# A change to a kernel

A Trainium2 kernel in raw Bass. Each change is traced through the code before it is run; then its result is given, and at the end why.

## The inputs

From the reference program:

~~~python
D_MODEL = 1024
BATCH = 1
SEQ = 256
DEPTH = 2
CHUNK = 64
Q_BLOCK = 128
N_A_LAYERS = DEPTH // 2
N_B_LAYERS = DEPTH - N_A_LAYERS
SSM_GROUP = 16
SSM_GROUPS = D_MODEL // SSM_GROUP
SSM_STATE = 64
DT_MIN = 0.001
DT_MAX = 0.1
N_HEADS = 16
QK_NOPE_DIM = 64
QK_ROPE_DIM = 32
V_HEAD_DIM = 64
Q_LORA_RANK = 256
KV_LORA_RANK = 256
ROPE_THETA = 10000.0
ATTN_SCALE = 1.0 / math.sqrt(QK_NOPE_DIM + QK_ROPE_DIM)
D_FF = ((8 * D_MODEL + 3 * 256 - 1) // (3 * 256)) * 256
EPS = 1e-6
DEPTH_2 = 1
N_META = 16
BLOCK_Q = 128
META_PAD = BLOCK_Q - N_META
ATTN_HEADS = 8
HEAD_DIM = 64
ATTN_WIDTH = ATTN_HEADS * HEAD_DIM
CONV_GROUPS = 8
CONV_WIDTH = 512
CONV_K = 3
D_FF_2 = 2816
NORM_EPS = 1e-6
IN_SPLITS = (ATTN_WIDTH, ATTN_WIDTH, ATTN_WIDTH, ATTN_HEADS,
             CONV_WIDTH, CONV_WIDTH, CONV_WIDTH, D_MODEL, D_MODEL)
IN_COLS = ATTN_WIDTH * 3 + ATTN_HEADS + CONV_WIDTH * 3 + D_MODEL * 2
_drawn_inputs = setup_inputs
def setup_inputs(seed=0):
    out = dict(first_inputs(seed))
    for name, value in second_inputs(seed + 1).items():
        if name != "x":
            out[name + "_2"] = value
    return out
def setup_inputs(seed=0):
    import zlib
    import numpy as np
    out = dict(_drawn_inputs(seed))
    spreads = {}
    factors = {'norm1_g': 8.0,
     'norm2_g': 4.294,
     's5_lam_re': 200.0,
     's5_log_dt': 2.708,
     's5_b_re': 3.537,
     's5_b_im': 3.44,
     's5_c_re': 3.438,
     's5_c_im': 3.49,
     's5_b_glu': 8.0,
     'kv_ada_b': 6.524,
     'kv_norm_g': 8.0,
     'kv_a_norm_g': 8.0,
     'k_nope_norm_g': 8.0,
     'k_rope_norm_g': 8.0,
     'mla_q_norm_g': 8.0,
     'mla_q_nope_norm_g': 8.0,
     'mla_q_rope_norm_g': 8.0,
     'b_forget_2': 95.088,
     'g_ffn2_post_2': 16.714,
     'meta_tokens_2': 6.545,
     'g_ffn1_pre_2': 8.0,
     'g_ffn1_post_2': 8.0,
     'g_mix_pre_2': 4.634,
     'g_mix_post_2': 7.512,
     'g_ffn2_pre_2': 3.071}
    for name, (base, spread) in spreads.items():
        noise = np.random.default_rng([zlib.crc32(name.encode()), seed]).standard_normal(out[name].shape)
        drawn = base * np.exp(spread * noise) if base else spread * noise
        out[name] = __import__('jax').numpy.asarray(drawn.astype(out[name].dtype))
    for name, factor in factors.items():
        out[name] = (out[name] * factor).astype(out[name].dtype)
    return out
~~~

## The kernel

This version passes the check below. Parts that the changes do not touch are left out, as marked.

~~~python
import math
import numpy as np
import concourse.bass as bass
from concourse import mybir
from contextlib import ExitStack
D = 1024
SEQ = 256
NMETA = 16
TALL = SEQ + NMETA
F = 2816
P = 128
KT = D // P
FT = F // P
EPS = 1e-6
HEADS1, NOPE, ROPE, VDIM = 16, 64, 32, 64
QK1 = NOPE + ROPE
HEADS2, DH2 = 8, 64
GROUPS, GCH, NST = 64, 16, 64
PAIRS = GROUPS // 2
CW = 512
CHUNK = 4
NCH = SEQ // CHUNK
# ... lines 23 to 39 left out
ADA_FRONT = 10
ADA_FFN0 = (10, 11, 24, 25, 26, 27, 12, 13, 14, 15)
# ... lines 42 to 58 stand in the diff
    half = (r[:, None] < 64) & (r[None, :] >= 64)
    c[:, C_MASK:C_MASK + P] = np.where(half, NEG, 0.0)
    c[:, C_MASK + 2 * P:C_MASK + 3 * P] = np.where(half, NEG, 0.0)
    c[:, C_T:C_T + NCH] = CHUNK * np.arange(NCH)
# ... lines 63 to 69 stand in the diff
    c[0:P:32, C_SEL] = 1.0
    return c
VROWS = [("ada_b", 96), ("kv_ada_b", 16), ("norm1_g", 16), ("norm2_g", 16), ("s5_d", 8), ("s5_b_glu", 8),
         ("kv_norm_g", 8), ("kv_a_norm_g", 2), ("mla_q_norm_g", 2), ("g_ffn1_pre_2", 8), ("g_ffn1_post_2", 8),
         ("g_mix_pre_2", 8), ("g_mix_post_2", 8), ("g_ffn2_pre_2", 8), ("g_ffn2_post_2", 8), ("conv_w_2", 12)]
VAT, _n = {}, 0
# ... lines 76 to 83 stand in the diff
    MUL, ADD, SUB = ALU.mult, ALU.add, ALU.subtract
    ctx = ExitStack()
    with ctx:
        def sb(name, shape, dt=fp32):
# ... lines 88 to 91 left out
        SQ = sb("SQ", [P, KT, TALL])
        CN = sb("CN", [P, C_END])
        VEC = sb("VEC", [P, 256])
        VROW = sb("VROW", [P, 2, P])
        MOD = sb("MOD", [P, 112])
# ... lines 97 to 113 left out
        PARTS = sb("PARTS", [P, ARENA_F], f32r)
        PS = ctx.enter_context(nc.psum_tensor("PS", [P, 8, 512], fp32))
        def arena(at, *shape, area=ARENA):
            n = 1
            for s in shape:
                n *= s
            v = area[:, at:at + n]
            if len(shape) == 2:
                v = v.rearrange("p (a b) -> p a b", b=shape[1])
            if len(shape) == 3:
                v = v.rearrange("p (a b c) -> p a b c", b=shape[1], c=shape[2])
# ... lines 125 to 131 stand in the diff
        CRAW, _ = arena(3 * 2 * KT * P, 2, KT, P)
        BRAW, at = arena(S5_AT, 2, PAIRS, GCH)
        BTMP, at = arena(at, 2, PAIRS, GCH)
        CTF, at = arena(LAYER_AT, CHUNK * 2, KT * P)
        KW_AT = at
        KWF, at = arena(KW_AT, CHUNK, KT * P)
        BDK, at = arena(KW_AT, 2, 2 * PAIRS * 32)
        CSET, _ = arena(KW_AT + 2 * KT * P, 4, PAIRS, GCH)
        CIM, _ = arena(LAYER_AT + 6 * KT * P, 2, PAIRS, GCH)
        COS, at = arena(at, 4, KT, NCH)
        SIN, at = arena(at, 4, KT, NCH)
        RMUL, at = arena(at, PAIRS, NCH)
        CTMP, _ = arena(at - 3 * 4 * KT * NCH, 4, PAIRS, GCH)
        WORK, at = arena(at, 4, 512)
        BPOW, _ = arena(at - 4 * 512, 4, PAIRS, GCH)
        LAM, at = arena(at, 8, PAIRS)
        POW, at = arena(at, 2 * CHUNK, PAIRS)
        WPOW, at = arena(at, 2 * CHUNK, PAIRS)
        PTMP, at = arena(at, 4, 64)
        R4, at = arena(at, 2, PAIRS)
        ROWS_AT = ARENA_F - 2 * 512
        assert at <= ROWS_AT, at
        ROWS, _ = arena(ROWS_AT, 2, 512)
        LROW = H[:, :, :].rearrange("p a b -> p (a b)").rearrange("p (a b) -> p a b", b=P)
        BD = SQ[:, :, :].rearrange("p a b -> p (a b)")[:, 0:2 * PAIRS * 32].rearrange("p (i k c) -> p i k c", i=2, c=32)
        CRE = SG[:, :, :, :].rearrange("p a b c -> p (a b c)")[:, 0:2 * PAIRS * GCH].rearrange("p (i k c) -> p i k c", i=2, c=GCH)
        WORK0, _ = arena(S5_AT, 4, 512)
        CT4, BT4 = ([[t[:, 2 * k + i, :].rearrange("p (k c) -> p k c", c=P) for i in range(2)] for k in range(CHUNK)]
                    for t in (CTF, BTF))
        KW4 = [KWF[:, d, :].rearrange("p (k c) -> p k c", c=P) for d in range(CHUNK)]
        WORK2, _ = arena(2 * KT * 256, 8, 512)
# ... lines 163 to 170 stand in the diff
        OAL, at = arena(at, KT, SEQ, area=PARTS)
        CKV, at = arena(at, 2, SEQ)
        QA, at = arena(at, 2, SEQ)
        KR, at = arena(at, 3, SEQ)
        COSQ, at = arena(at, SEQ)
        SINQ, at = arena(at, SEQ)
        SQH, at = arena(at, 2, 2 * SEQ)
        ROT, at = arena(at, 2 * SEQ)
        SM1, at = arena(at, 3, 3 * P)
        PT1, at = arena(at, 2, 3 * P)
        POSF, at = arena(at, 2, SEQ)
        assert at <= ROWS_AT
        POSI, at = arena(at, SEQ)
        assert at <= ROWS_AT
        POSI = POSI.bitcast(i32)
        YB, at = arena(LAYER_AT, KT, TALL)
        MIX_AT = at
        HIDH, at = arena(at, FT, TALL, area=PARTS)
        HIDL, at = arena(at, FT, TALL, area=PARTS)
        AD_AT = ROWS_AT - 2 * KT * 256
        assert at <= AD_AT
        ADW, _ = arena(AD_AT - 4 * 512, 3, 4, 512)
        assert at <= AD_AT - 4 * 512
        OUTT, _ = arena(AD_AT, 2, D)
# ... lines 195 to 197 left out
        at = MIX_AT
        Q2, at = arena(at, 4, SEQ)
        K2, at = arena(at, 4, TALL)
        V2, at = arena(at, 3, HEADS2 * DH2)
        CB, at = arena(at, 4, SEQ)
        CC, at = arena(at, 4, TCONV)
        CU, at = arena(at, 4, TCONV)
        GAT, at = arena(at, 2 * KT, SEQ)
        FROW, at = arena(at, 6, TALL)
        FQ, at = arena(at, 2, HEADS2)
        FB, at = arena(at, HEADS2, 416)
        SM2, at = arena(at, 3, 416)
        PT2, at = arena(at, 2, 640)
        CBH, at = arena(at, 4, SEQ, area=PARTS)
        CBL, at = arena(at, 4, SEQ, area=PARTS)
        assert at <= ARENA_F, at
        O2H, _ = arena(LAYER_AT, 4, SEQ, area=PARTS)
        O2L, _ = arena(LAYER_AT + 4 * SEQ, 4, SEQ, area=PARTS)
        CONV_OUT = [PS[:, b, c:c + SEQ] for b, c in ((7, 0), (7, SEQ), (5, 0), (5, SEQ), (6, 0), (6, SEQ), (7, 0), (7, SEQ))]
# ... lines 217 to 223 stand in the diff
            return VEC[:, VAT[name] + m:VAT[name] + m + 1]
        def w_view(name, *lead):
            w = A[name]
            for l in lead:
                w = w[l]
            return w.rearrange("(k p) c -> p k c", p=P)
        UNITS = []
        AT = {}
        def stream(label, view, kts, c0, c1, width):
            AT[label] = len(UNITS)
            for c in range(c0, c1, width):
                UNITS.append((view[:, kts[0]:kts[1], c:min(c + width, c1)], kts[1] - kts[0], min(width, c1 - c)))
# ... lines 236 to 243 left out
        stream("ada_front", ADA0, (0, KT), 0, ADA_FRONT * 512, 256)
        stream("glu", w_view("s5_w_glu", 0), (0, KT), 0, D, 256)
        stream_ffn("ffn0", w_view("ffn_w_gate", 0), 0, w_view("ffn_w_up", 0), 0, w_view("ffn_w_down", 0))
# ... lines 247 to 254 stand in the diff
        w1 = w_view("w_ffn1_in_2", 0)
        stream_ffn("ffn2", w1, 0, w1, F // 256, w_view("w_ffn1_out_2", 0))
        wi = w_view("w_in_2", 0)
# ... lines 258 to 268 left out
        for _label, _n in (("glu", 4), ("wo", 4), ("q2", 21), ("attn_br", 2), ("conv_br", 2), ("w_out", 4)):
# ... lines 270 to 274 left out
        def width(u):
            _, a, b = UNITS[u]
# ... lines 277 to 280 left out
        def parts(u, kts, cols):
            return [w[:, u % SLOTS, 0:kts * cols].rearrange("p (k c) -> p k c", c=cols) for w in (WH, WL)]
# ... lines 283 to 289 stand in the diff
            ada_used bu_ready prod_ready v_ready y_ready gelu_ready sig_ready
# ... lines 291 to 297 stand in the diff
        ada_loaded = [sem(f"ada_loaded{h}") for h in range(3)]
        S = {n: sem(n) for n in names}
# ... lines 300 to 313 left out
        S_BANK = (0, 1)
# ... lines 315 to 320 left out
        KEYS = ((NMETA, P), (NMETA + P, P), (0, NMETA))
        def x_of(n):
# ... lines 323 to 328 stand in the diff
        block = ctx.enter_context(nc.Block())
        @block.sync
        def _(sp):
            def take(u, dst, src, iteration=None, per=4):
                if u >= SLOTS:
                    sp.wait_ge(S["unit_done"], u - SLOTS + 1 if iteration is None
                               else iteration * per + (u - SLOTS + 1))
                sp.dma_start(dst, src).then_inc(w_loaded[u % SLOTS], 16)
            sp.dma_start(CN[:, 0:C_LATE], A["consts"][:, 0:C_LATE]).then_inc(S["const_loaded"], 16)
            sp.dma_start(XIN[:, :, :], A["x"][0].rearrange("(a p) c -> p a c", p=P)).then_inc(S["x_loaded"], 16)
            u = 0
            while u < len(UNITS):
                if u == 2:
                    sp.dma_start(CN[:, C_LATE:], A["consts"][:, C_LATE:]).then_inc(S["late_loaded"], 16)
                if u == SLOTS:
                    sp.wait_ge(S["vrow_zero"], 1)
                    for name, rows in VROWS:
                        src = A[name]
                        flat = src.rearrange(" ".join("abc"[:len(src.shape)]) + " -> (" + " ".join("abc"[:len(src.shape)]) + ")") \
                            if len(src.shape) > 1 else src
# ... lines 349 to 359 stand in the diff
                    u += 1
# ... lines 361 to 380 left out
            for b in range(4):
                a, c = b // 2, b % 2 * 512
                sp.wait_ge(S["out_copied"], b + 1)
                sp.dma_start(out[0, a * P:(a + 1) * P, c:c + 512], OUTT[:, a, c:c + 512]).then_inc(S["stored"], 16)
            sp.wait_ge(S["stored"], 64)
        @block.gpsimd
        def _(pool):
            nc.gpsimd.memset(VROW[:, :, :], 0.0).then_inc(S["vrow_zero"], 1)
            for i, name in enumerate(("s5_b_re", "s5_b_im")):
                pool.dma_start(BRAW[:, i, :, :], A[name][0].rearrange("(k two) n c -> (two n) k c", two=2))\
                    .then_inc(S["b_loaded"], 16)
            for i, name in enumerate(("s5_c_re", "s5_c_im")):
                for d in range(2):
                    pool.dma_start(CRAW[:, i, :, d * NST:(d + 1) * NST],
                                   A[name][0].rearrange("(k g) c n -> (g c) k n", g=8)).then_inc(S["cm_loaded"], 16)
# ... lines 396 to 398 left out
            for n in range(2 * len(ADA_FFN0)):
                s, h = ADA_FFN0[n // 2], n % 2
                w, at = (ADA0, s) if s < 12 else (ADA1, s - 12) if s < 24 else (ADA_KV, s - 24)
# ... lines 402 to 412 stand in the diff
            def link(ins):
                steps[0] += 1
                ins.then_inc(S["act_step"], 1)
                act.wait_ge(S["act_step"], steps[0])
            def squares(n, label=None):
                x, T = x_of(n), N_TOK[n]
                for m in range(KT):
# ... lines 420 to 424 left out
                    nc.scalar.activation(SQ[:, m, 0:T], x[:, m, :], ACT.Square).then_inc(S["norm_sq"], 1)
            def std(n):
# ... lines 427 to 431 left out
                nc.scalar.activation(RSTD[:, 0:T], STD[:, 0:T], ACT.Exp, scale=-0.5).then_inc(S["norm_std"], 1)
            def gained(n, gains, m0, m1):
                x, T = x_of(n), N_TOK[n]
                for m in range(m0, m1):
                    act.wait_ge(S["res_ready"], KT * NORM_IN[n] + m + 1)
                    nc.scalar.activation(HH[:, m, 0:T], x[:, m, :], ACT.Copy, scale=gains[:, m:m + 1]).then_inc(S["norm_hi"], 1)
# ... lines 438 to 444 left out
            def shift(n, col):
                for m in range(KT):
                    act.wait_ge(S["norm_scaled"], KT * SCALED[n] + m + 1)
                    nc.scalar.activation(H[:, m, 0:SEQ], H[:, m, 0:SEQ], ACT.Identity,
                                         bias=MOD[:, col + m:col + m + 1]).then_inc(S["h_ready"], 1)
            def high(n, col=None):
                T = N_TOK[n]
                for m in range(KT):
# ... lines 453 to 455 left out
                    else:
                        ins = nc.scalar.activation(HH[:, m, 0:T], SQ[:, m, 0:T], ACT.Identity,
                                                   bias=MOD[:, col + m:col + m + 1])
# ... lines 459 to 547 left out
            def b_blocks(k):
# ... lines 549 to 552 left out
                for i in range(2):
# ... lines 554 to 556 left out
                    dst = BD[:, i, :, :] if k is None else BDK[:, k % 2, :].rearrange("p (i k c) -> p i k c", i=2, c=32)[:, i, :, :]
# ... lines 558 to 560 left out
            def c_blocks(k):
                act.wait_ge(S["c_pow"], k + 1)
                for i in range(2):
                    for g in range(2):
                        dst = CT4[k][i].rearrange("p k (q g c) -> p (k q) g c", g=2, c=GCH)[:, :, g, :]
                        ins = nc.scalar.activation(dst, CSET[:, 2 * (k % 2) + i, :, :], ACT.Copy, scale=half[g])
                ins.then_inc(S["ct_exp"], 1)
            def bt_out(k):
                for i in range(2):
                    act.wait_ge(S["bt_ready"], 2 * k + i + 1)
                    src = PS[:, 2 * i:2 * i + 2, :].rearrange("p b (k n) -> p (b k) n", n=P)
# ... lines 572 to 606 left out
            nc.scalar.activation(RMUL[:, :, 0:1], R4[:, 0, :].unsqueeze(2), ACT.Copy, scale=0.0).then_inc(S["r_ready"], 1)
# ... lines 608 to 620 left out
            for c in range(4):
                act.wait_ge(S["unit_done"], AT["glu"] + c + 1)
                if c >= 2:
                    act.wait_ge(S["res_ready"], KT * R_GLU + 2 * (c - 1))
                for half in range(2):
                    nc.scalar.activation(SG[:, c % 2, half, 0:SEQ], PS[:, 2 * (c % 2) + half, 0:SEQ], ACT.Sigmoid,
                                         bias=vec("s5_b_glu", 2 * c + half)).then_inc(S["sig_ready"], 1)
# ... lines 628 to 632 left out
            w_highs("ffn0", 2, 3)
# ... lines 634 to 689 stand in the diff
                    q, k = SM1[:, h % 3, 0:P], SM1[:, h % 3, P:3 * P]
                    b = 4 * (h % 3)
                    nc.scalar.activation(q, q, ACT.Exp, bias=SMALL[:, b:b + 1], accum_out=SMALL[:, b + 2:b + 3])
                    nc.scalar.activation(k, k, ACT.Exp, bias=SMALL[:, b + 1:b + 2], accum_out=SMALL[:, b + 3:b + 4])\
                        .then_inc(S["exp_ready"], 1)
                if 2 <= h <= HEADS1 + 1:
# ... lines 696 to 699 left out
                    nc.scalar.copy(PT1[:, g % 2, :], PS[:, 2 + g % 2, 0:3 * P]).then_inc(S["pt_copied"], 1)
                if h % 2 == 1 and h <= 11:
                    row_copy(ADA_LAST + 2 + h // 2)
                if h >= 3 and h % 2 == 0:
                    g = h - 3
                    act.wait_ge(S["o_ready"], g + 1)
                    nc.scalar.copy(OAH[:, g // 2, :], PS[:, 4 + g // 2 % 2, 0:SEQ]).then_inc(S["o_hi"], 1)
# ... lines 707 to 794 left out
        def _(dve):
            steps = [0]
            def link(ins):
                steps[0] += 1
                ins.then_inc(S["dve_step"], 1)
                dve.wait_ge(S["dve_step"], steps[0])
# ... lines 801 to 1124 left out
            for kt in range(KT):
# ... lines 1126 to 1128 left out
                V.tensor_tensor(HL[:, kt, 0:SEQ], SQ[:, kt, 0:SEQ], HH[:, kt, 0:SEQ].bitcast(fp32), SUB).then_inc(S["gelu_ready"], 1)
# ... lines 1130 to 1151 left out
            for c0, c1, at in ((96, 112, 8), (48, 64, 24)):
                modulation(c0, c1, PS[:, 2, SEQ + at:SEQ + at + c1 - c0])
            gain(2, 48 + ADA_SCALE1, VAT["norm1_g"] + KT)
            link(gain(4, KV_SCALE, VAT["kv_norm_g"]))
# ... lines 1156 to 1162 stand in the diff
            link(V.tensor_scalar(POSF[R, 1, :], POSF[R, 0, :], 1.0 / TWO_PI, MAGIC, MUL, ADD))
            link(V.tensor_scalar(POSF[R, 1, :], POSF[R, 1, :], MAGIC, None, SUB))
            for c in (C1, C2, C3):
                link(V.scalar_tensor_tensor(POSF[R, 0, :], POSF[R, 1, :], -c, POSF[R, 0, :], MUL, ADD))
            link(V.tensor_scalar(POSF[R, 0, :], POSF[R, 0, :], PI_IN, -PI_IN, ALU.min, ALU.max))
            V.scalar_tensor_tensor(POSF[R, 1, :], POSF[R, 0, :], -1.0, POSF[R, 0, :], MUL, ALU.max).then_inc(S["rope_ang"], 1)
            dve.wait_ge(S["kv_std"], 2)
# ... lines 1170 to 1219 stand in the diff
            for h in range(HEADS1 + 1):
                if h < HEADS1:
                    dve.wait_ge(S["s_ready"], h + 1)
# ... lines 1223 to 1230 left out
                if h >= 1:
                    g = h - 1
                    v, b = SM1[:, g % 3, :], 4 * (g % 3)
                    dve.wait_ge(S["exp_ready"], g + 1)
# ... lines 1235 to 1242 stand in the diff
            for k in (6, 7):
                heads_low(k)
            dve.wait_ge(S["ada_cols"], ADA_LAST + 8)
            dve.wait_ge(S["pt_copied"], HEADS1)
            modulation(72, 96, PS[:, 2, 384:408])
            gain(3, 48 + ADA_SCALE2, VAT["norm2_g"] + KT).then_inc(S["ada_used"], 1)
# ... lines 1249 to 1252 left out
            for m in range(KT):
                if m % 2 == 0:
                    dve.wait_ge(S["unit_done"], AT["wo"] + m // 2 + 1)
                V.scalar_tensor_tensor(X[:, m, NMETA:], PS[:, (6 + m) % 8, 0:SEQ], MOD[:, 48 + ADA_GATE1 + m:49 + ADA_GATE1 + m],
                                       X[:, m, NMETA:], MUL, ADD).then_inc(S["res_ready"], 1)
# ... lines 1258 to 1303 left out
            for i in range(4):
                dst = CB if i < 2 else CC
# ... lines 1306 to 1326 left out
                V.tensor_tensor(O2L[:, k, :], PS[:, 4, 0:SEQ], O2H[:, k, :].bitcast(fp32), SUB).then_inc(S["o2_copied"], 1)
# ... lines 1328 to 1374 left out
                    V.tensor_tensor(SQ[:, 4:8, 0:SEQ], CB[:, :, :], CC[:, :, 0:SEQ], MUL).then_inc(S["conv_raw"], 1)
# ... lines 1376 to 1390 left out
                        V.tensor_tensor(SQ[:, k, 0:SEQ], GAT[:, k, :], GAT[:, KT + k, :], ADD).then_inc(S["mix_sum"], 1)
# ... lines 1392 to 1417 left out
        def _(pe):
            def mm(o, lhsT, rhs, start, stop):
                return nc.tensor.matmul(o, lhsT, rhs, start=start, stop=stop)
            def loaded(u, i=None):
                n = 16 * (u // SLOTS + 1)
                pe.wait_ge(w_loaded[u % SLOTS], n if i is None else i * 16 + n)
# ... lines 1424 to 1669 left out
            def b_u(kt):
# ... lines 1671 to 1675 left out
                for a in range(2):
                    for t in range(CHUNK):
                        for q in range(4):
                            rows = slice(32 * q, 32 * q + 32)
# ... lines 1680 to 1683 left out
            def taps(d):
# ... lines 1685 to 1694 left out
                for kt in range(KT):
                    for i in range(2):
                        for q in range(4):
                            rows = slice(32 * q, 32 * q + 32)
                            c0 = kt % 4 * P + 32 * q
                            ins = mm(PS[rows, 5 + kt // 4, c0:c0 + 32], BD[:, i, 4 * kt + q, :], CT4[d][i][:, kt, rows], i == 0, i == 1)
                ins.then_inc(S["k_ready"], 1)
            def y_of(kt):
# ... lines 1703 to 1710 left out
                for t in range(CHUNK):
                    for i in range(2):
                        for q in range(4):
                            rows = slice(32 * q, 32 * q + 32)
# ... lines 1715 to 1740 left out
            stat(2)
# ... lines 1742 to 1748 stand in the diff
                    if b == 0 and k == 0:
                        pe.wait_ge(S["norm_std"], 3)
                    ins = mm(PS[0:n, b, 0:SEQ], w[:, k, c0:c0 + n], HK[:, k, :], k == 0, k == KT - 1)
            ins.then_inc(S["unit_done"], 1)
            linear(AT["dq"], [3, 4], H, SEQ, first=("h_ready", KT * 2))
            pe.wait_ge(S["kv_sq"], 5)
# ... lines 1755 to 1825 stand in the diff
                    if g >= 2:
# ... lines 1827 to 1832 left out
                if h >= 3:
# ... lines 1834 to 1837 left out
                    r = slice(64 * (g % 2), 64 * (g % 2) + 64)
                    o = 4 + g // 2 % 2
                    mm(PS[r, o, 0:SEQ], VT[:, 0, g * VDIM:(g + 1) * VDIM], PT1[:, g % 2, 0:SEQ], True, False)
                    mm(PS[r, o, P:SEQ], VT[:, 1, g * VDIM:(g + 1) * VDIM], PT1[:, g % 2, SEQ:], False, True).then_inc(S["o_ready"], 1)
                if h % 2 == 0 and h <= 10:
# ... lines 1843 to 1849 stand in the diff
            ffn(1)
# ... lines 1851 to 1864 left out
            for c in range(2):
# ... lines 1866 to 1872 left out
                ins.then_inc(S["unit_done"], 1)
# ... lines 1874 to 1909 left out
            def turn(g):
# ... lines 1911 to 1913 left out
                for kt, qt, bank, c0 in ((0, 0, 2, 0), (0, 1, 2, P), (1, 1, 2, 2 * P), (2, 0, 3, 0), (2, 1, 3, P)):
                    k0, keys = KEYS[kt]
# ... lines 1916 to 1963 left out
            ins.then_inc(S["unit_done"], 1)
# ... lines 1965 to 1981 left out
def kernel(**inputs):
# ... lines 1983 to 1987 left out
    def give(name, a):
# ... lines 1989 to 1996 stand in the diff
    return _run(nc, [arrays], core_ids=[0]).results[0]["out"]
~~~

## The check

Each version is built for the chip and then run in the instruction-level simulator with its race detector on. The run must end, and the outputs must be finite and agree with the reference within bounds. A version can fail by a data race, a semaphore race, a deadlock, NaN or inf, wrong values, a read of memory that it has not written, or a refusal by the build. The simulator fills memory that was never written with NaN and refuses most reads of bytes that still belong to an earlier tile.

## Change 1, to the kernel above

~~~diff
--- before.py
+++ after.py
@@ -42,17 +42,19 @@
 ADA_MLA = (16, 17, 18, 19, 20, 21, 22, 23)
 C_ID, C_ONE1024, C_T, C_INV, C_EPS, C_HPI, C_ONE, C_SEL, C_HALF = 0, 128, 256, 320, 321, 322, 323, 324, 325
 C_LATE = C_ONE256 = 336
-C_BLK, C_ROT, C_TRI, C_MASK, C_END = 464, 592, 720, 1136, 1520
+C_B64, C_B32, C_ROT, C_TRI, C_MASK, C_END = 464, 592, 720, 848, 1264, 1648
 def constants():
     c = np.zeros((P, C_END), np.float32)
     c[:, C_ID:C_ID + P] = np.eye(P)
     c[:, C_ONE1024:C_ONE1024 + P] = 1.0 / D
     c[:, C_ONE256:C_ONE256 + P] = 1.0 / 256
-    c[0:NOPE, C_BLK:C_BLK + NOPE] = 1.0 / NOPE
-    c[NOPE:QK1, C_BLK + NOPE:C_BLK + QK1] = 1.0 / ROPE
-    for j in range(ROPE // 2):
-        c[NOPE + ROPE // 2 + j, C_ROT + NOPE + j] = -1.0
-        c[NOPE + j, C_ROT + NOPE + ROPE // 2 + j] = 1.0
+    for i in range(P // NOPE):
+        c[i * NOPE:(i + 1) * NOPE, C_B64 + i * NOPE:C_B64 + (i + 1) * NOPE] = 1.0 / NOPE
+    for i in range(P // ROPE):
+        c[i * ROPE:(i + 1) * ROPE, C_B32 + i * ROPE:C_B32 + (i + 1) * ROPE] = 1.0 / ROPE
+        for j in range(ROPE // 2):
+            c[i * ROPE + ROPE // 2 + j, C_ROT + i * ROPE + j] = -1.0
+            c[i * ROPE + j, C_ROT + i * ROPE + ROPE // 2 + j] = 1.0
     r = np.arange(P)
     for q, (at, keys) in enumerate(QT2):
         c[:, C_TRI + at:C_TRI + at + keys] = np.where(np.arange(keys)[None, :] <= (NMETA + q * P + r)[:, None], 0.0, NEG)
@@ -63,7 +65,7 @@
     for g in range(2):
         c[:, C_HALF + g] = r // 64 == g
     inv = 1.0 / (np.float32(10000.0) ** (np.arange(0, ROPE, 2, dtype=np.float32) / np.float32(ROPE)))
-    c[NOPE:QK1, C_INV] = np.concatenate([inv, inv])
+    c[:, C_INV] = np.tile(inv, 2 * P // ROPE)
     c[:, C_EPS] = EPS
     c[:, C_HPI] = math.pi / 2
     c[:, C_ONE] = 1.0
@@ -76,8 +78,10 @@
 for _name, _rows in VROWS:
     VAT[_name] = _n
     _n += _rows
-VAT["q96"], VAT["k96"] = _n, _n + 1
-assert VAT["norm1_g"] + 16 == P and _n + 2 <= 2 * P
+HEAD_GAINS = (("mla_q_nope_norm_g", 2), ("mla_q_rope_norm_g", 4), ("k_nope_norm_g", 2), ("k_rope_norm_g", 1))
+for _i, (_name, _) in enumerate(HEAD_GAINS):
+    VAT[_name] = _n + _i
+assert VAT["norm1_g"] + 16 == P and _n + 4 <= 2 * P
 def build(nc, A, out):
     fp32, i32, f32r = mybir.dt.float32, mybir.dt.int32, mybir.dt.float32r
     ALU, ACT, AX = mybir.AluOpType, mybir.ActivationFunctionType, mybir.AxisListType
@@ -125,7 +129,7 @@
             return v, at + n
         WH, at = arena(0, SLOTS, KT * 256, area=PARTS)
         S5_AT = at
-        SDH, _ = arena(0, HEADS1, 2 * SEQ)
+        SDH, _ = arena(0, 10, 2 * SEQ)
         HL, at = arena(at, KT, TALL, area=PARTS)
         LAYER_AT = at
         BTF, _ = arena(0, CHUNK * 2, KT * P)
@@ -163,8 +167,10 @@
         PC2, PS2 = ([v.rearrange("p (a q j) -> p q a j", a=2, j=NCH) for v in
                      [t[:, 2 * b + i, :] for t, n in ((WORK0, 2), (WORK, 2), (WORK2, 4)) for b in range(n)]] for i in range(2))
         XIN = SQ[:, :, :].rearrange("p a b -> p (a b)")[:, 0:2 * D].rearrange("p (a b) -> p a b", b=D)
-        QH, at = arena(LAYER_AT, HEADS1, SEQ)
-        KH, at = arena(at, HEADS1, SEQ)
+        QN, at = arena(LAYER_AT, HEADS1 // 2, SEQ)
+        KN, at = arena(at, HEADS1 // 2, SEQ)
+        QR, at = arena(at, HEADS1 // 4, SEQ)
+        KR4, at = arena(at, SEQ)
         VT, at = arena(at, 2, HEADS1 * VDIM)
         HK, at = arena(at, KT, SEQ)
         OAH, _ = arena(at - KT * SEQ, KT, SEQ, area=PARTS)
@@ -217,7 +223,8 @@
         ident = CN[:, C_ID:C_ID + P]
         ones1024 = CN[:, C_ONE1024:C_ONE1024 + P]
         ones256 = CN[:, C_ONE256:C_ONE256 + P]
-        blk = CN[:, C_BLK:C_BLK + P]
+        blk64 = CN[:, C_B64:C_B64 + P]
+        blk32 = CN[:, C_B32:C_B32 + P]
         rot = CN[:, C_ROT:C_ROT + P]
         eps, hpi, one = CN[:, C_EPS:C_EPS + 1], CN[:, C_HPI:C_HPI + 1], CN[:, C_ONE:C_ONE + 1]
         def vec(name, m):
@@ -247,8 +254,10 @@
         stream("kva", w_view("w_kv_a"), (0, KT), 0, 288, 288)
         stream("dq", w_view("mla_w_dq", 0), (0, KT), 0, 256, 256)
         stream("ada_gap", ADA1, (0, KT), (ADA_MLA[0] - 12) * 512, (ADA_MLA[2] - 12) * 512, 256)
-        stream("kvb", w_view("w_kv_b"), (0, 2), 0, 2048, 1024)
-        stream("uq", w_view("mla_w_uq", 0), (0, 2), 0, 1536, 768)
+        stream("uqr", w_view("mla_w_uq", 0), (0, 2), 1024, 1536, 512)
+        stream("uqn", w_view("mla_w_uq", 0), (0, 2), 0, 1024, 1024)
+        stream("kvn", w_view("w_kv_b"), (0, 2), 0, 1024, 1024)
+        stream("kvv", w_view("w_kv_b"), (0, 2), 1024, 2048, 1024)
         stream("ada_late", ADA1, (0, KT), (ADA_MLA[2] - 12) * 512, (ADA_MLA[-1] - 11) * 512, 256)
         stream("wo", w_view("mla_w_o", 0), (0, KT), 0, D, 256)
         stream_ffn("ffn1", w_view("ffn_w_gate", 1), 0, w_view("ffn_w_up", 1), 0, w_view("ffn_w_down", 1))
@@ -283,7 +292,7 @@
         def slot(u, kts, cols):
             return RING[:, u % SLOTS, 0:kts * cols].rearrange("p (k c) -> p k c", c=cols)
         w_loaded = [sem(f"w_loaded{s}") for s in range(SLOTS)]
-        names = """unit_done rope_used const_loaded x_loaded meta_loaded vrow_zero vrow_loaded c_loaded s5_loaded b_loaded cm_loaded pos_loaded bf_loaded
+        names = """unit_done v_proj const_loaded x_loaded meta_loaded vrow_zero vrow_loaded c_loaded s5_loaded b_loaded cm_loaded pos_loaded bf_loaded
             tr_ready tr_used lam_ready lam_used bt_ready bt_used ct_ready ct_used bd_zero cact_ready late_loaded cexp_ready lrow_dve lrow_act
             lam_pow b_pow c_pow ct_exp bd_exp k_ready k_used r_ready turn_low s_done gelu_read ada_sum
             scan_ready z_ready meta_used row_copied ada_cols turn_sin turn_cos xt_ready res_ready norm_sq norm_stat norm_std norm_scaled h_ready
@@ -291,7 +300,7 @@
             silu_ready hid_ready kv_sq kv_stat kv_std kv_norm kr_rot kr_done hp_proj hp_sq hp_stat hp_ln hp_raw hp_std hp_scaled hp_rot hp_done
             v_copied hk_scaled hk_ready s_ready s_sb smax_ready exp_ready prob_ready pt_ready pt_copied o_ready o_copied
             rope_sin rope_ang meta_ready qk_copied v2_copied f_act f_dve f_ready fb_ready fq_ready fb_copied fq_copied
-            gelu_hi w_hi w_lo norm_hi hid_hi hid_lo o_hi post_scaled q_cos mix_sum mix_hi conv_raw conv_hi o2_hi s2_ready s2_sb s2_max s2_exp s2_prob pt2_ready pt2_copied o2_ready o2_copied
+            gelu_hi w_hi w_lo norm_hi hid_hi hid_lo o_hi post_scaled mix_sum mix_hi conv_raw conv_hi o2_hi s2_ready s2_sb s2_max s2_exp s2_prob pt2_ready pt2_copied o2_ready o2_copied
             c_copied u_ready conv_ready gate_ready ya_ready mix_ready mix_part out_tr out_copied stored
             gate_scaled up_read shift_hi rc_ready rc_copied f_scaled gat_scaled yg_ready xo_ready xo_copied yo_ready row_std
             dve_step act_step pool_step""".split()
@@ -323,6 +332,12 @@
             if n in (5, 7, 9):
                 return YB[:, :, 0:N_TOK[n]]
             return X[:, :, TALL - N_TOK[n]:TALL]
+        HP_LAST = {1: "uqr", 5: "uqn", 9: "kvn"}
+        HP_COUNT = {s: s + 1 - sum(t < s for t in HP_LAST) for s in range(10)}
+        HP_GAIN = ["mla_q_rope_norm_g"] * 2 + ["mla_q_nope_norm_g"] * 4 + ["k_nope_norm_g"] * 4
+        def pack(s):
+            t, i = (QR, s) if s < 2 else (QN, s - 2) if s < 6 else (KN, s - 6)
+            return t[:, 2 * i:2 * i + 2, :].rearrange("p a t -> p (a t)")
         T_CH = CN[:, C_T:C_T + NCH].unsqueeze(1).broadcast_to([P, PAIRS, NCH])
         def by_pair(t):
             return t[:, :, :, :].rearrange("p q k j -> p (q k) j")
@@ -349,11 +364,12 @@
                         flat = flat.rearrange("(r c) -> r c", c=P)
                         at = VAT[name]
                         sp.dma_start(VROW[at % P:at % P + rows, at // P, :], flat).then_inc(S["vrow_loaded"], 16)
-                    for at, parts in ((VAT["q96"], ("mla_q_nope_norm_g", "mla_q_rope_norm_g")),
-                                      (VAT["k96"], ("k_nope_norm_g", "k_rope_norm_g"))):
-                        for name, c0, n in zip(parts, (0, NOPE), (NOPE, ROPE)):
-                            src = A[name] if len(A[name].shape) == 2 else A[name].unsqueeze(0)
-                            sp.dma_start(VROW[at % P:at % P + 1, 1, c0:c0 + n], src).then_inc(S["vrow_loaded"], 16)
+                    for name, n in HEAD_GAINS:
+                        src = A[name] if len(A[name].shape) == 2 else A[name].unsqueeze(0)
+                        c = src.shape[1]
+                        at = VAT[name] % P
+                        sp.dma_start(VROW[at:at + 1, 1, 0:n * c].rearrange("p (n c) -> p n c", n=n),
+                                     src.unsqueeze(1).broadcast_to([1, n, c])).then_inc(S["vrow_loaded"], 16)
                 view, kts, cols = UNITS[u]
                 if view != "ffn":
                     take(u, slot(u, kts, cols), view)
@@ -402,11 +418,6 @@
                 if n >= 3:
                     pool.wait_ge(S["ada_sum"], n - 2)
                 pool.dma_start(ADW[:, n % 3, :, :], w[:, 4 * h:4 * h + 4, at * 512:(at + 1) * 512]).then_inc(ada_loaded[n % 3], 16)
-            for s1 in range(HEADS1 // 2):
-                pool.wait_ge(S["hp_rot"], s1 + 1)
-                q = QH[NOPE:QK1, 2 * s1:2 * s1 + 2, :]
-                nc.gpsimd.tensor_tensor(q, q, COSQ[NOPE:QK1, :].unsqueeze(1).broadcast_to([ROPE, 2, SEQ]), MUL)\
-                    .then_inc(S["q_cos"], 1)
         @block.scalar
         def _(act):
             steps = [0]
@@ -634,56 +645,50 @@
             silu_ffn(0)
             squares(2)
             std(2)
-            act.dma_start(POSI[NOPE:QK1, :], A["positions"].broadcast_to([ROPE, SEQ])).then_inc(S["pos_loaded"], 16)
+            act.dma_start(POSI[:, :], A["positions"].broadcast_to([P, SEQ])).then_inc(S["pos_loaded"], 16)
             for m in range(KT):
                 act.wait_ge(S["hk_scaled"], m + 1)
                 nc.scalar.activation(HK[:, m, :], HK[:, m, :], ACT.Identity, bias=MOD[:, KV_SHIFT + m:KV_SHIFT + m + 1])\
                     .then_inc(S["hk_ready"], 1)
             shift(2, 48 + ADA_SHIFT1)
             act.wait_ge(S["rope_ang"], 1)
-            nc.scalar.activation(SINQ[NOPE:QK1, :], POSF[NOPE:QK1, 0, :], ACT.Sin)
-            nc.scalar.activation(COSQ[NOPE:QK1, :], POSF[NOPE:QK1, 1, :], ACT.Sin, scale=-1.0, bias=hpi[NOPE:QK1])\
+            nc.scalar.activation(SINQ[:, :], POSF[:, 0, :], ACT.Sin)
+            nc.scalar.activation(COSQ[:, :], POSF[:, 1, :], ACT.Sin, scale=-1.0, bias=hpi)\
                 .then_inc(S["rope_sin"], 1)
             act.wait_ge(S["unit_done"], AT["kva"] + 1)
             nc.scalar.preload_act_table_set("natural_log_exp_and_others")
             for b in range(3):
-                rows = P if b < 2 else QK1
+                rows = P if b < 2 else ROPE
                 nc.scalar.activation(SQ[0:rows, b, 0:SEQ], PS[0:rows, b, 0:SEQ], ACT.Square).then_inc(S["kv_sq"], 1)
             act.wait_ge(S["unit_done"], AT["dq"] + 1)
             for b in range(3, 5):
                 nc.scalar.activation(SQ[:, b, 0:SEQ], PS[:, b, 0:SEQ], ACT.Square).then_inc(S["kv_sq"], 1)
             act.wait_ge(S["kv_stat"], 1)
             nc.scalar.activation(STD[:, :], PS[:, 5, :], ACT.Ln, bias=eps)
-            link(nc.scalar.activation(SDH[0:QK1, 0, 0:SEQ], PS[0:QK1, 6, 0:SEQ], ACT.Ln, bias=eps[0:QK1]))
+            link(nc.scalar.activation(SDH[0:ROPE, 0, 0:SEQ], PS[0:ROPE, 6, 0:SEQ], ACT.Ln, bias=eps[0:ROPE]))
             nc.scalar.activation(STD[:, :], STD[:, :], ACT.Exp, scale=-0.5).then_inc(S["kv_std"], 1)
-            nc.scalar.activation(SDH[0:QK1, 0, 0:SEQ], SDH[0:QK1, 0, 0:SEQ], ACT.Exp, scale=-0.5).then_inc(S["kv_std"], 1)
+            nc.scalar.activation(SDH[0:ROPE, 0, 0:SEQ], SDH[0:ROPE, 0, 0:SEQ], ACT.Exp, scale=-0.5).then_inc(S["kv_std"], 1)
             row_copy(ADA_LAST)
             row_copy(ADA_LAST + 1)
-            for s in range(17):
-                if s < 16:
-                    rows = NOPE if s < 8 else QK1
+            for s in range(11):
+                if s < 10:
                     act.wait_ge(S["hp_raw"], s + 1)
                     if s >= 2:
                         act.wait_ge(S["hp_stat"], s - 1)
-                    h = 2 * (s % 8)
-                    raw = (KH if s < 8 else QH)[0:rows, h:h + 2, :].rearrange("p a t -> p (a t)")
-                    nc.scalar.activation(SQH[0:rows, s % 2, :], raw, ACT.Square).then_inc(S["hp_sq"], 1)
-                if s in (4, 8):
-                    c = s // 4 - 1
-                    act.wait_ge(S["unit_done"], AT["kvb"] + c + 1)
-                    for tt in range(2):
-                        nc.scalar.copy(VT[:, tt, c * 512:(c + 1) * 512], PS[:, 6 + tt, :]).then_inc(S["v_copied"], 1)
+                    nc.scalar.activation(SQH[:, s % 2, :], pack(s), ACT.Square).then_inc(S["hp_sq"], 1)
                 if s >= 1:
                     s1 = s - 1
-                    rows = NOPE if s1 < 8 else QK1
                     act.wait_ge(S["hp_stat"], s1 + 1)
                     if s1 == 0:
                         act.wait_ge(S["kv_norm"], 1)
-                    nc.scalar.activation(SDH[0:rows, s1, :], PS[0:rows, 2 + s1 % 2, :], ACT.Ln, bias=eps[0:rows]).then_inc(S["hp_ln"], 1)
-                    if s1 % 4 == 3:
-                        sd = SDH[0:rows, s1 - 3:s1 + 1, :]
+                    nc.scalar.activation(SDH[:, s1, :], PS[:, 2 + s1 % 2, :], ACT.Ln, bias=eps).then_inc(S["hp_ln"], 1)
+                    if s1 % 2:
+                        sd = SDH[:, s1 - 1:s1 + 1, :]
                         act.wait_ge(S["hp_ln"], s1 + 1)
                         nc.scalar.activation(sd, sd, ACT.Exp, scale=-0.5).then_inc(S["hp_std"], 1)
+            for n in range(4):
+                act.wait_ge(S["v_proj"], n + 1)
+                nc.scalar.copy(VT[:, n % 2, n // 2 * 512:(n // 2 + 1) * 512], PS[:, 4 + n, :]).then_inc(S["v_copied"], 1)
             for h in range(HEADS1 + 3):
                 if h < HEADS1:
                     act.wait_ge(S["smax_ready"], h + 1)
@@ -1156,7 +1161,7 @@
             rstd(2)
             scaled(2, GS[:, 4, :], HK, "hk_scaled")
             scaled(2, GS[:, 2, :], H, "norm_scaled")
-            R = slice(NOPE, QK1)
+            R, K = slice(0, P), slice(0, ROPE)
             dve.wait_ge(S["pos_loaded"], 16)
             link(V.tensor_copy(POSF[R, 0, :], POSI[R, :]))
             link(V.tensor_scalar(POSF[R, 0, :], POSF[R, 0, :], CN[R, C_INV:C_INV + 1], None, MUL))
@@ -1170,50 +1175,46 @@
             for i in range(2):
                 V.scalar_tensor_tensor(CKV[:, i, :], PS[:, i, 0:SEQ], vec("kv_a_norm_g", i), STD[:, 0:SEQ], MUL, MUL)
                 V.scalar_tensor_tensor(QA[:, i, :], PS[:, 3 + i, 0:SEQ], vec("mla_q_norm_g", i), STD[:, SEQ:], MUL, MUL)
-            V.scalar_tensor_tensor(KR[0:QK1, 0, :], PS[0:QK1, 2, 0:SEQ], VEC[0:QK1, VAT["k96"]:VAT["k96"] + 1],
-                                   SDH[0:QK1, 0, 0:SEQ], MUL, MUL).then_inc(S["kv_norm"], 1)
+            V.scalar_tensor_tensor(KR[K, 0, :], PS[K, 2, 0:SEQ], VEC[K, VAT["k_rope_norm_g"]:VAT["k_rope_norm_g"] + 1],
+                                   SDH[K, 0, 0:SEQ], MUL, MUL).then_inc(S["kv_norm"], 1)
             dve.wait_ge(S["rope_sin"], 1)
             dve.wait_ge(S["kr_rot"], 1)
-            V.tensor_tensor(KR[R, 1, :], PS[R, 7, 0:SEQ], SINQ[R, :], MUL)
-            link(V.tensor_tensor(KR[R, 2, :], KR[R, 0, :], COSQ[R, :], MUL))
-            link(V.tensor_tensor(KR[R, 1, :], KR[R, 1, :], KR[R, 2, :], ADD))
+            V.tensor_tensor(KR[K, 1, :], PS[K, 7, 0:SEQ], SINQ[K, :], MUL)
+            link(V.tensor_tensor(KR[K, 2, :], KR[K, 0, :], COSQ[K, :], MUL))
             dve.wait_ge(S["ada_cols"], ADA_LAST + 2)
             modulation(64, 72, PS[:, 6, 384:392])
-            V.tensor_copy(KH[R, :, :], KR[R, 1, :].unsqueeze(1).broadcast_to([ROPE, HEADS1, SEQ])).then_inc(S["kr_done"], 1)
-            def two(ap):
-                return ap.rearrange("p a t -> p (a t)")
-            def pair_of(s):
-                dst, g = (KH, VAT["k96"]) if s < 8 else (QH, VAT["q96"])
-                rows = NOPE if s < 8 else QK1
-                h = 2 * (s % 8)
-                return rows, two(dst[0:rows, h:h + 2, :]), g
-            def rope(s1):
-                dve.wait_ge(S["hp_rot"], s1 + 1)
-                q = QH[R, 2 * s1:2 * s1 + 2, :]
-                sin = SINQ[R, :].unsqueeze(1).broadcast_to([ROPE, 2, SEQ])
-                V.tensor_tensor(ROT[R, :].rearrange("p (a t) -> p a t", a=2),
-                                PS[R, 6, :].rearrange("p (a t) -> p a t", a=2), sin, MUL).then_inc(S["rope_used"], 1)
-                dve.wait_ge(S["q_cos"], s1 + 1)
-                dve.wait_ge(S["rope_used"], s1 + 1)
-                V.tensor_tensor(two(q), two(q), ROT[R, :], ADD).then_inc(S["hp_done"], 1)
-                dve.wait_ge(S["hp_done"], s1 + 1)
-            for s in range(18):
-                if s < 16:
-                    rows, v, _ = pair_of(s)
-                    if s in (11, 15):
-                        dve.wait_ge(S["unit_done"], AT["uq"] + (s - 7) // 4)
-                    else:
-                        dve.wait_ge(S["hp_proj"], s + 1 if s < 11 else s)
-                    V.tensor_copy(v, PS[0:rows, s % 2, :]).then_inc(S["hp_raw"], 1)
-                if s == 17:
+            def raw(s):
+                if s in HP_LAST:
+                    dve.wait_ge(S["unit_done"], AT[HP_LAST[s]] + 1)
+                else:
+                    dve.wait_ge(S["hp_proj"], HP_COUNT[s])
+                V.tensor_copy(pack(s), PS[:, s % 2, :]).then_inc(S["hp_raw"], 1)
+            def normed(n):
+                dve.wait_ge(S["hp_std"], n + 1)
+                dve.wait_ge(S["hp_raw"], 2 * n + 2)
+                for s in (2 * n, 2 * n + 1):
+                    V.scalar_tensor_tensor(pack(s), pack(s), vec(HP_GAIN[s], 0), SDH[:, s, :], MUL, MUL).then_inc(S["hp_scaled"], 1)
+            def rope(s):
+                dve.wait_ge(S["hp_rot"], s + 1)
+                sin, cos = (t[:, :].unsqueeze(1).broadcast_to([P, 2, SEQ]) for t in (SINQ, COSQ))
+                q, turned_q = QR[:, 2 * s:2 * s + 2, :], ROT[:, :].rearrange("p (a t) -> p a t", a=2)
+                V.tensor_tensor(turned_q, PS[:, 4 + s, :].rearrange("p (a t) -> p a t", a=2), sin, MUL)
+                link(V.tensor_tensor(q, q, cos, MUL))
+                V.tensor_tensor(q, q, turned_q, ADD).then_inc(S["hp_done"], 1)
+                dve.wait_ge(S["hp_done"], s + 1)
+            for s in range(10):
+                raw(s)
+                if s == 1:
+                    for i in range(P // ROPE):
+                        ins = V.tensor_tensor(KR4[i * ROPE:(i + 1) * ROPE, :], KR[K, 1, :], KR[K, 2, :], ADD)
+                    ins.then_inc(S["kr_done"], 1)
+                if s in (4, 6, 8):
+                    normed((s - 4) // 2)
+                if s == 7:
                     rope(0)
                     rope(1)
-                if s % 4 == 1 and s >= 5:
-                    dve.wait_ge(S["hp_std"], s // 4)
-                    dve.wait_ge(S["hp_raw"], s - 1)
-                    for s1 in range(s - 5, s - 1):
-                        rows, v, g = pair_of(s1)
-                        V.scalar_tensor_tensor(v, v, VEC[0:rows, g:g + 1], SDH[0:rows, s1, :], MUL, MUL).then_inc(S["hp_scaled"], 1)
+            normed(3)
+            normed(4)
             def heads_low(k):
                 dve.wait_ge(S["o_hi"], k + 1)
                 V.tensor_tensor(OAL[:, k, :], PS[:, 4 + k % 2, 0:SEQ], OAH[:, k, :].bitcast(fp32), SUB).then_inc(S["o_copied"], 1)
@@ -1235,8 +1236,6 @@
                     link(V.reciprocal(SMALL[:, b + 2:b + 4], SMALL[:, b + 2:b + 4]))
                     V.tensor_scalar(v[:, 0:P], v[:, 0:P], SMALL[:, b + 2:b + 3], None, MUL)
                     V.tensor_scalar(v[:, P:], v[:, P:], SMALL[:, b + 3:b + 4], None, MUL).then_inc(S["prob_ready"], 1)
-                if h % 2 == 0 and h // 2 + 2 < HEADS1 // 2:
-                    rope(h // 2 + 2)
                 if h >= 6 and h % 2 == 0:
                     heads_low((h - 6) // 2)
             w_lows("wo", 0)
@@ -1742,7 +1741,7 @@
             u = AT["kva"]
             loaded(u)
             w = slot(u, KT, 288)
-            for b, (c0, n) in enumerate(((0, P), (P, P), (192, QK1))):
+            for b, (c0, n) in enumerate(((0, P), (P, P), (2 * P, ROPE))):
                 for k in range(KT):
                     if b == 0:
                         pe.wait_ge(S["hk_ready"], k + 1)
@@ -1755,71 +1754,62 @@
             for i, (b, c0) in enumerate(((0, 0), (3, SEQ))):
                 for k in range(2):
                     mm(PS[:, 5, c0:c0 + SEQ], ones256, SQ[:, b + k, 0:SEQ], k == 0, k == 1)
-            mm(PS[0:QK1, 6, 0:SEQ], blk[0:QK1, 0:QK1], SQ[0:QK1, 2, 0:SEQ], True, True).then_inc(S["kv_stat"], 1)
+            mm(PS[0:ROPE, 6, 0:SEQ], blk32[0:ROPE, 0:ROPE], SQ[0:ROPE, 2, 0:SEQ], True, True).then_inc(S["kv_stat"], 1)
             ada_rows(ADA_LAST)
             ada_rows(ADA_LAST + 1)
             pe.wait_ge(S["kv_norm"], 1)
             ada_cols(ADA_LAST)
             ada_cols(ADA_LAST + 1)
-            mm(PS[0:QK1, 7, 0:SEQ], rot[0:QK1, 0:QK1], KR[0:QK1, 0, :], True, True).then_inc(S["kr_rot"], 1)
+            mm(PS[0:ROPE, 7, 0:SEQ], rot[0:ROPE, 0:ROPE], KR[0:ROPE, 0, :], True, True).then_inc(S["kr_rot"], 1)
             def project(s):
-                c, i = s // 4, s % 4
-                kv = c < 2
-                u = AT["kvb"] + c if kv else AT["uq"] + c - 2
+                label, i, cols, src = ("uqr", s, 512, QA) if s < 2 else ("uqn", s - 2, 1024, QA) if s < 6 else ("kvn", s - 6, 1024, CKV)
                 if i == 0:
-                    loaded(u)
-                cols, per, rows, src = (1024, 128, NOPE, CKV) if kv else (768, QK1, QK1, QA)
-                w = slot(u, 2, cols)
+                    loaded(AT[label])
+                w = slot(AT[label], 2, cols)
                 if s >= 2:
                     pe.wait_ge(S["hp_raw"], s - 1)
                 for j in range(2):
-                    c0 = (2 * i + j) * per
+                    c0 = (2 * i + j) * P
                     for k in range(2):
-                        ins = mm(PS[0:rows, s % 2, j * SEQ:(j + 1) * SEQ], w[:, k, c0:c0 + rows], src[:, k, :], k == 0, k == 1)
-                if kv and i == 3:
-                    ins.then_inc(S["hp_proj"], 1)
-                    heads = w.rearrange("p k (h c) -> p k h c", c=128)
-                    if c == 0:
-                        pe.wait_ge(S["kr_done"], 1)
-                    else:
-                        pe.wait_ge(S["v_copied"], 2)
-                    for tt in range(2):
-                        for k in range(2):
-                            ins = mm(PS[:, 6 + tt, :], CKV[:, k, tt * P:(tt + 1) * P], heads[:, k, :, NOPE:], k == 0, k == 1)
-                    ins.then_inc(S["unit_done"], 1)
-                elif i == 3:
-                    ins.then_inc(S["unit_done"], 1)
-                else:
-                    ins.then_inc(S["hp_proj"], 1)
+                        ins = mm(PS[:, s % 2, j * SEQ:(j + 1) * SEQ], w[:, k, c0:c0 + P], src[:, k, :], k == 0, k == 1)
+                ins.then_inc(S["unit_done"] if s in HP_LAST else S["hp_proj"], 1)
             def mean_square(s):
-                rows = NOPE if s < 8 else QK1
                 pe.wait_ge(S["hp_sq"], s + 1)
                 if s >= 2:
                     pe.wait_ge(S["hp_ln"], s - 1)
-                mm(PS[0:rows, 2 + s % 2, :], blk[0:rows, 0:rows], SQH[0:rows, s % 2, :], True, True).then_inc(S["hp_stat"], 1)
-            for s in range(17):
-                if s < 16:
-                    project(s)
+                mm(PS[:, 2 + s % 2, :], blk32 if s < 2 else blk64, SQH[:, s % 2, :], True, True).then_inc(S["hp_stat"], 1)
+            def rotate(s):
+                pe.wait_ge(S["hp_scaled"], s + 1)
+                mm(PS[:, 4 + s, :], rot, pack(s), True, True).then_inc(S["hp_rot"], 1)
+            for s in range(10):
+                project(s)
                 if s >= 1:
                     mean_square(s - 1)
-            def rotate(s1):
-                pe.wait_ge(S["hp_scaled"], 8 + s1 + 1)
-                if s1 >= 1:
-                    pe.wait_ge(S["rope_used"], s1)
-                mm(PS[0:QK1, 6, :], rot[0:QK1, 0:QK1], QH[0:QK1, 2 * s1:2 * s1 + 2, :].rearrange("p a t -> p (a t)"),
-                   True, True).then_inc(S["hp_rot"], 1)
+                if s == 6:
+                    rotate(0)
+                    rotate(1)
+            pe.wait_ge(S["kr_done"], 1)
+            pe.wait_ge(S["hp_done"], 2)
+            loaded(AT["kvv"])
+            w = slot(AT["kvv"], 2, 1024)
+            for n in range(4):
+                if n == 1:
+                    mean_square(9)
+                for k in range(2):
+                    ins = mm(PS[:, 4 + n, :], CKV[:, k, n % 2 * P:(n % 2 + 1) * P], w[:, k, n // 2 * 512:(n // 2 + 1) * 512], k == 0, k == 1)
+                ins.then_inc(S["v_proj"], 1)
             pe.wait_ge(S["v_copied"], 4)
-            rotate(0)
-            rotate(1)
             for h in range(HEADS1 + 3):
-                if h % 2 == 0 and h // 2 + 2 < HEADS1 // 2:
-                    rotate(h // 2 + 2)
                 if h < HEADS1:
-                    pe.wait_ge(S["hp_done"], h // 2 + 1)
+                    pe.wait_ge(S["hp_scaled"], 7 + h // 4)
                     if h >= 2:
                         pe.wait_ge(S["s_sb"], h - 1)
-                    mm(PS[:, S_BANK[h % 2], 0:P], QH[0:QK1, h, 0:P], KH[0:QK1, h, 0:P], True, True)
-                    mm(PS[:, S_BANK[h % 2], P:3 * P], QH[0:QK1, h, P:], KH[0:QK1, h, :], True, True).then_inc(S["s_ready"], 1)
+                    n, r = (slice(rows * (h % (P // rows)), rows * (h % (P // rows)) + rows) for rows in (NOPE, ROPE))
+                    for q, keys in ((slice(0, P), slice(0, P)), (slice(P, SEQ), slice(0, SEQ))):
+                        o = PS[:, S_BANK[h % 2], q.start:q.start + keys.stop]
+                        mm(o, QN[n, h // 2, q], KN[n, h // 2, keys], True, False)
+                        ins = mm(o, QR[r, h // 4, q], KR4[r, keys], False, True)
+                    ins.then_inc(S["s_ready"], 1)
                 if 2 <= h <= HEADS1 + 1:
                     g = h - 2
                     pe.wait_ge(S["prob_ready"], g + 1)
@@ -1843,7 +1833,6 @@
                     ada_rows(ADA_LAST + 2 + h // 2)
                 if h >= 13:
                     keep_busy(8, OAH)
-            pe.wait_ge(S["rope_used"], 8)
             pe.wait_ge(S["s_sb"], HEADS1)
             for c in range(4):
                 linear3(AT["wo"] + c, [(6 + 2 * c) % 8, (7 + 2 * c) % 8], (OAH, OAL), SEQ, first=("o_copied", 0) if c == 0 else None)
@@ -1989,8 +1978,13 @@
         a = np.ascontiguousarray(a)
         arrays[f"in_{name}"] = a
         aps[name] = nc.dram_tensor(f"in_{name}", a.shape, _mybir.dt.from_np(a.dtype), kind="ExternalInput").ap()
+    laid = dict(inputs)
+    kv = np.asarray(inputs["w_kv_b"]).reshape(-1, HEADS1, NOPE + VDIM)
+    laid["w_kv_b"] = np.concatenate([kv[:, :, :NOPE].reshape(-1, HEADS1 * NOPE), kv[:, :, NOPE:].reshape(-1, HEADS1 * VDIM)], axis=1)
+    uq = np.asarray(inputs["mla_w_uq"]).reshape(-1, 256, HEADS1, QK1)
+    laid["mla_w_uq"] = np.concatenate([uq[..., :NOPE].reshape(-1, 256, HEADS1 * NOPE), uq[..., NOPE:].reshape(-1, 256, HEADS1 * ROPE)], axis=2)
     for name in _INS:
-        give(name, inputs[name])
+        give(name, laid[name])
     give("consts", constants())
     out = nc.dram_tensor("out", (1, SEQ, D), _mybir.dt.float32, kind="ExternalOutput").ap()
     build(nc, aps, out)
~~~

### Trace

1. Hunks, in order.
- Constants: `C_BLK` becomes `C_B64` and `C_B32`, `C_END` 1520 to 1648, `C_ROT` tiled, `C_INV` on all rows.
- `HEAD_GAINS`: four VEC columns replace `q96` and `k96`.
- Arena: `SDH` 16 to 10 rows; `QH`, `KH` become `QN`, `KN`, `QR`, `KR4`.
- Streams: `kvb` (2 units) and `uq` (2 units) become `uqr`, `uqn`, `kvn`, `kvv` (1 each).
- Names: `rope_used` and `q_cos` go, `v_proj` comes.
- `HP_LAST`, `HP_COUNT`, `HP_GAIN`, `pack`: ten packs of two 128-row chunks.
- SP: gains loaded tiled. Pool: the cosine loop is removed.
- ACT: ten squares and logs, five exponentials, four V copies.
- DVE: rope on all partitions, `raw`, `normed`, `rope`, `KR4` built four times.
- PE: `project`, `mean_square`, `rotate`, V products, scores as two accumulating matmuls.
- Host: weight columns reordered.

2. Constants. `C_TRI` 848 + 416 = 1264 = `C_MASK`; 1264 + 384 = 1648 = `C_END`. `C_ROT` 592 + 128 = 720, but `C_B64` = 464, `C_B32` = 592, `C_ROT` = 720 and `C_TRI` = 848 by the tuple. Each 128-column block fits.

3. Gains. The `VROWS` sum is 96+16+16+16+8+8+8+2+2+48+12 = 232, so the four columns are 232 to 235, and 236 ≤ 256. The row is `VAT[name] % P`, in half 1. Widths are 2·64, 4·32, 2·64 and 1·32. Four DMAs replace four, so the `vrow_loaded` total is unchanged. `k_rope_norm_g` is read only on `K` = rows 0 to 31, which is what is filled.

4. Arena. The new block is 2048+2048+1024+256 = 5376 words against 8192, so everything behind it moves down. Could `POSI` now land in live ffn0 memory? Its offset from `LAYER_AT` is 17792; `HIDH` and `HIDL` end at 2176+11968 = 14144, but `ADW`, which ffn0 also uses, covers it. Its DMA follows `std(2)` on ACT, which needs the statistics of the finished ffn0 residual. Closed.

5. Pack pipeline, first trips. `project(0)` and `project(1)` fill banks 0 and 1, and `HP_COUNT[0]` = 1. `raw(1)` waits `unit_done` ≥ AT["uqr"]+1, which s = 1 increments. `project(2)` waits `hp_raw` 1. ACT squares s = 0, 1, then at s = 2 waits `hp_stat` 1. PE runs `mean_square(0)` after `project(1)`. No circle.

6. Middle trip. DVE at s = 4 does `raw(4)` then `normed(0)`, needing `hp_std` 1. ACT gives that at loop s = 2 after `hp_stat` 2, which PE gives after `project(2)`. PE at s = 6 does `project(6)` (`hp_raw` 5, given before `normed(0)`), `mean_square(5)`, then `rotate(0)` and `rotate(1)`, which need `hp_scaled` 2. `mean_square(5)` needs `hp_sq` 6, so `raw(5)`; its `unit_done` comes from `project(5)`. DVE at s = 7 does `raw(7)` after `project(7)`, then both ropes. These progress.

7. Removed waits. `rope_used` guarded bank 6. The rotations now sit in banks 4 and 5, each used once, and PE waits `hp_done` 2 before V overwrites them. The Pool multiply moved to DVE, linked before the add. `kr_done` orders the bank 6 and 7 reads before V. Each is replaced.

8. `KR4[96:128]` is written from `KR[K, 1, :]` and `KR[K, 2, :]`, both inputs starting in quadrant 0, so the two-input quadrant rule of the Trainium skill's VectorE page is met.

9. Scores. `hp_scaled` ≥ 7 + h//4 gives 7 at h = 0 (pack 6 done) and 10 at h = 15. `KN` pack 6 holds heads 0 to 3. For h = 1 the contraction rows are 64:128 and then 32:64 into the same bank columns: two different row tiles. The Trainium skill's PSUM page says different row tiles cannot access one bank at the same time and that software must order them. No wait stands between the two matmuls. Whether this is an exposure on the chip is not shown: the page reports errors or wrong sums for different row tiles of one tiling mode, and the two tiles here have 64 and 32 rows. Whether the simulator overlaps two in-order TensorE matmuls is not shown, so it stays open.

10. `unit_done`. `take` and every consumer index by unit number, so each unit must add exactly one. Before, the four units `kvb` 0, 1 and `uq` 0, 1 gave four: two after V (`ins.then_inc(S["unit_done"], 1)` following the `heads` products) and two at `elif i == 3`. Now `project` has `ins.then_inc(S["unit_done"] if s in HP_LAST else S["hp_proj"], 1)` with `HP_LAST = {1: "uqr", 5: "uqn", 9: "kvn"}`, which is three.

11. Who increments for `kvv`? Its loop ends `ins.then_inc(S["v_proj"], 1)` for n = 0 to 3, followed by `pe.wait_ge(S["v_copied"], 4)` and the head loop. That span is printed whole, with no `unit_done` in it. ACT waits on `v_proj` and increments only `v_copied`. The unit count of the four streams is still four, so `AT` of every later label is unchanged, and from here the semaphore stays one behind.

12. Follow it. `take(u)` waits u − SLOTS + 1, so SP refills one unit late, which the ring depth may absorb. How `row_copy` waits for the `ada_late` rows is left out. At the output projection, DVE has `dve.wait_ge(S["unit_done"], AT["wo"] + m // 2 + 1)`. At m = 0 it needs AT["wo"]+1, which arrives after the second wo unit. At m = 6 it needs AT["wo"]+4, but after all four wo units the value is AT["wo"]+3.

13. Could the next unit lift it? The next stream is ffn1, whose input is made from the residual, and `gained` waits `res_ready` for each m (`act.wait_ge(S["res_ready"], KT * NORM_IN[n] + m + 1)`). The adds for m = 6, 7 are exactly those not issued. PE waits for that input, ACT for `res_ready`, DVE for `unit_done`. The circle is closed. An unseen increment inside `ada_rows` cannot repay it, because that code is untouched and was balanced before.

14. Weighing. The missing `kvv` increment stalls on every schedule, at the wo residual at the latest and perhaps earlier at an unseen row wait. The row-tile sharing of step 9 precedes it in time but depends on how TensorE order is modelled. Values before the stall look right. The forecast is a hang.

Verdict before the run: it deadlocks (chance of passing: 4 in 100).

### Result

The version deadlocked.

~~~text
DeadlockException: Deadlock detected!
simulate(): machine quiescent with 5 timeline(s) still parked — deadlock:
  Core 0: PE waits for ACT, ACT waits for PE.
  The program has branches, so an instruction said to be still to come may never run.
  Core 0: PE is stuck at I-7835 (EventSemaphore, just before kernel.py:1419): row_copied (Sem149) is 12 and must be >= 13. ACT I-1338 (TensorCopy, kernel.py:549) would add 1, but comes 1 instruction after I-1337, where ACT is stuck; 5 more instructions would add to it.
  Core 0: ACT is stuck at I-1337 (EventSemaphore, just before kernel.py:549): unit_done (Sem107) is 73 and must be >= 74. PE I-7852 (Matmult, kernel.py:1419) would add 1, but comes 16 instructions after I-7835, where PE is stuck; 104 more instructions would add to it.
  Core 0: PL is stuck at I-13048 (EventSemaphore, just after kernel.py:420): barrier_Pool_Activation_PE_DVE_SP_gather (Sem96) is 0 and must be >= 4. SP I-13045 (Drain, just after kernel.py:400) would add 1, but comes 181 instructions after I-272, where SP is stuck; 3 more instructions would add to it.
  Core 0: DVE is stuck at I-3099 (EventSemaphore, just before kernel.py:1227): s_ready (Sem187) is 3 and must be >= 4. PE I-7867 (Matmult, kernel.py:1419) would add 1, but comes 29 instructions after I-7835, where PE is stuck; 12 more instructions would add to it.
  Core 0: SP is stuck at I-272 (DMACopy, kernel.py:351): unit_done (Sem107) is 73 and must be >= 74. PE I-7852 (Matmult, kernel.py:1419) would add 1, but comes 16 instructions after I-7835, where PE is stuck; 104 more instructions would add to it.
~~~

## Trying a fix

Step 11 found the fault: the `kvv` products give no `unit_done`. ACT and SP both read 73 and need 74. ACT likely stands in the `row_copy` that step 12 left open, so PE lacks `row_copied` 13, and DVE lacks `s_ready` 4 behind PE.

~~~diff
--- before.py
+++ after.py
@@ -688,5 +688,8 @@
                         nc.scalar.activation(sd, sd, ACT.Exp, scale=-0.5).then_inc(S["hp_std"], 1)
             for n in range(4):
-                act.wait_ge(S["v_proj"], n + 1)
+                if n == 3:
+                    act.wait_ge(S["unit_done"], AT["kvv"] + 1)
+                else:
+                    act.wait_ge(S["v_proj"], n + 1)
                 nc.scalar.copy(VT[:, n % 2, n // 2 * 512:(n // 2 + 1) * 512], PS[:, 4 + n, :]).then_inc(S["v_copied"], 1)
             for h in range(HEADS1 + 3):
@@ -1798,5 +1801,5 @@
                 for k in range(2):
                     ins = mm(PS[:, 4 + n, :], CKV[:, k, n % 2 * P:(n % 2 + 1) * P], w[:, k, n // 2 * 512:(n // 2 + 1) * 512], k == 0, k == 1)
-                ins.then_inc(S["v_proj"], 1)
+                ins.then_inc(S["unit_done"] if n == 3 else S["v_proj"], 1)
             pe.wait_ge(S["v_copied"], 4)
             for h in range(HEADS1 + 3):
~~~

The last V product now counts unit `kvv`, and ACT waits for that count before its fourth copy, so all four streams give one increment each. `v_proj` ends at 3, which its three waits match. The new wait counts the right product, and PE waits for `v_copied` 4 before any later unit. The stall hid most of the heads: the row tiles that share a score bank, and the values, remain the main risk. Chance of passing: 85 in 100.

The patched version passed the check.

The pass confirms that one increment for `kvv` was all that was missing for the check; the patched version was not run on a chip. The patch cures the fault. It gives up nothing: ACT's fourth copy waits for the same product as before, now by its unit count. The last product is the place, since SP may refill the slot after that count. The naming of `row_copy` rested on left-out lines, and the pass does not prove it.

## Why change 1 failed

The rule, one increment per streamed unit, comes from the code: SP's refills and the printed `unit_done` waits of ACT and DVE count units by unit number. Before the change the V products closed each `kvb` unit with `ins.then_inc(S["unit_done"], 1)`, and ACT's V copies waited on that same count. The circle is semaphore arithmetic, so a chip would hang too.

The trace in hindsight. The forecast of a hang was right. Steps 10 and 11 decided it, and they hold. Step 2's "`C_ROT` 592 + 128 = 720" is false: 592 is `C_B32`, and `C_ROT` is 720, as the same sentence then says. Steps 12 and 13 follow the stall to the wo residual; the run stopped sooner, in the head loop, at the "unseen row wait" that step 14 allowed for, so the wo stall itself was not seen. Step 9's two row tiles in one bank also stand in the patched version. The simulator accepted them there, which leaves the chip open: the Trainium skill's PSUM page reports errors or wrong sums for writes from different row tiles of one tiling mode, and the two tiles here have 64 and 32 rows.

To carry over. When a change splits or renames streamed weight units that share one counting semaphore, count the increments per unit on the producer, and check that a unit whose matmuls signal a new semaphore still advances the shared one.
